# A change to a kernel

A Trainium2 kernel in raw Bass. Each change is traced through the code before it is run; then its result is given, and at the end why.

## The inputs

From the reference program:

~~~python
D_MODEL = 1024
BATCH = 1
SEQ = 256
DEPTH = 2
N_MIXERS = 2
N_RET_LAYERS = (DEPTH + 1) // 2
N_CONV_LAYERS = DEPTH // 2
RET_HEADS = D_MODEL // 256
RET_QK_DIM = D_MODEL // RET_HEADS
RET_V_DIM = 2 * D_MODEL // RET_HEADS
RET_CHUNK = 128
ROPE_BASE = 10000.0
CONV_WIDTH = 31
FF_DIM = 7 * D_MODEL // 2
N_EXPERTS = 8
TOP_K = 2
EPS = 1e-6
kernel_name = "hybrid_retention_conformer_moe"
_drawn_inputs = setup_inputs
def setup_inputs(seed: int = 0) -> dict:
    key = jax.random.key(seed)
    ks = jax.random.split(key, 20)
    f32 = jnp.float32
    D, F, E = D_MODEL, FF_DIM, N_EXPERTS
    ret_in = 2 * RET_HEADS * RET_QK_DIM + 2 * RET_HEADS * RET_V_DIM
    ret_v = RET_HEADS * RET_V_DIM
    def nrm(k, shape, fan_in):
        return jax.random.normal(k, shape, f32) * (fan_in ** -0.5)
    def gain(k, shape):
        return 1.0 + 0.02 * jax.random.normal(k, shape, f32)
    def bias(k, shape):
        return 0.02 * jax.random.normal(k, shape, f32)
    return {
        "x": jax.random.normal(ks[0], (BATCH, SEQ, D), f32),
        "positions": jnp.broadcast_to(jnp.arange(SEQ, dtype=jnp.int32)[None, :], (BATCH, SEQ)),
        "norm_mix_g": gain(ks[1], (DEPTH, D)),
        "norm_ffn_g": gain(ks[2], (DEPTH, D)),
        "final_norm_g": gain(ks[3], (D,)),
        "ret_w_in": nrm(ks[4], (N_RET_LAYERS, D, ret_in), D),
        "ret_w_out": nrm(ks[5], (N_RET_LAYERS, ret_v, D), ret_v),
        "conv_w_pw1": nrm(ks[6], (N_CONV_LAYERS, D, 2 * D), D),
        "conv_b_pw1": bias(ks[7], (N_CONV_LAYERS, 2 * D)),
        "conv_w_dw": nrm(ks[8], (N_CONV_LAYERS, CONV_WIDTH, D), CONV_WIDTH),
        "conv_b_dw": bias(ks[9], (N_CONV_LAYERS, D)),
        "conv_ln_g": gain(ks[10], (N_CONV_LAYERS, D)),
        "conv_ln_b": bias(ks[11], (N_CONV_LAYERS, D)),
        "conv_w_pw2": nrm(ks[12], (N_CONV_LAYERS, D, D), D),
        "conv_b_pw2": bias(ks[13], (N_CONV_LAYERS, D)),
        "ffn_w_gu": nrm(ks[14], (N_RET_LAYERS, D, 2 * F), D),
        "ffn_w_down": nrm(ks[15], (N_RET_LAYERS, F, D), F),
        "moe_w_router": nrm(ks[16], (N_CONV_LAYERS, D, E), D),
        "moe_w_gu": nrm(ks[17], (N_CONV_LAYERS, E, D, 2 * F), D),
        "moe_w_down": nrm(ks[18], (N_CONV_LAYERS, E, F, D), F),
    }
def setup_inputs(seed=0):
    import zlib
    import numpy as np
    out = dict(_drawn_inputs(seed))
    spreads = {}
    factors = {'final_norm_g': 9.07,
     'conv_b_pw1': 3.942,
     'conv_ln_g': 2.844,
     'conv_ln_b': 6.661,
     'conv_b_pw2': 4.827}
    for name, (base, spread) in spreads.items():
        noise = np.random.default_rng([zlib.crc32(name.encode()), seed]).standard_normal(out[name].shape)
        drawn = base * np.exp(spread * noise) if base else spread * noise
        out[name] = __import__('jax').numpy.asarray(drawn.astype(out[name].dtype))
    for name, factor in factors.items():
        out[name] = (out[name] * factor).astype(out[name].dtype)
    return out
~~~

## The kernel

This version passes the check below. Parts that the changes do not touch are left out, as marked.

~~~python
import numpy as np
import concourse.bass as bass
from concourse import mybir
from contextlib import ExitStack
SEQ, D, P = 256, 1024, 128
TILES = SEQ // P
HEADS, DQK, DV = 4, 256, 512
FF, NE = 3584, 8
TAPS = 31
EPS = 1e-6
BANK = 512
DC = D // P
RAW, SPLIT = 6, 3
BLK = 2048
STEPS = FF // BANK
STEP_BLOCKS = 6
# ... lines 17 to 20 left out
B_MOE = B_PW2 + 4
# ... lines 22 to 24 left out
MOE_BLOCKS = STEPS * STEP_BLOCKS
# ... lines 26 to 28 left out
SOLO, MAINS, SIDE = 3, 4, 7
B_MAIN = B_MOE + SOLO * MOE_BLOCKS
S_MAIN = STEPS + SOLO * STEPS
MIXED = 8
ROUND = STEPS + 2
def trunk(nc, x, positions, norm_mix_g, norm_ffn_g, final_norm_g, ret_w_in, ret_w_out, conv_w_pw1,
# ... lines 35 to 39 left out
    with ctx:
        ctx.enter_context(nc.allow_non_contiguous_dma(reason="small vectors"))
        cursor = [(nc.sbuf_base + 63) // 64 * 64]
        def at(name, shape, dt, where=None):
            size = int(np.prod(shape[1:])) * 4
            off = cursor[0] if where is None else where
            if where is None:
                cursor[0] += (size + 63) // 64 * 64
            assert off + size <= nc.sbuf_usable_end, (name, off + size)
            return nc.alloc_sbuf_tensor_at(name, shape, dt, offset=off)
# ... lines 50 to 52 left out
        res = at("res", [P, TILES, D], f32)
# ... lines 54 to 87 left out
        S = at("S", [P, 2, 384], f32, r_at + 8192)
# ... lines 89 to 102 left out
        conv_at = stage_at + 16384
# ... lines 104 to 110 left out
        warm = at("warm", [P, 2], f32, conv_at + 16384 + 9152 + 12288)
        diag = at("diag", [P, 8, P], f32, stage_at + 8192)
        zh = at("zh", [P, TILES, D], f32r, conv_at)
        zl = at("zl", [P, TILES, D], f32r, conv_at + 8192)
        hT32 = at("hT32", [P, DC, SEQ], f32, conv_at + 16384)
        m_at = conv_at + 24576
        yh = at("yh", [P, 2, D], f32r, m_at)
        yl = at("yl", [P, 2, D], f32r, m_at + 8192)
        onehot = at("onehot", [P, TILES, 2 * P], f32r, m_at + 16384)
        onehotT = at("onehotT", [P, 2, SEQ], f32r, m_at + 18432)
# ... lines 121 to 131 left out
        comb = at("comb", [P, TILES, NE + 1], f32, m_at + 23232)
# ... lines 133 to 136 left out
        z_rows = nc.dram_tensor("z_rows", (SEQ + 1, D), f32, kind="Internal").ap()
        table = nc.dram_tensor("slot_table", (2 * NE * P, 1), f32, kind="Internal").ap()
        by_slot = table.rearrange("(p n) o -> p (n o)", p=P)
        xg = at("xg", [P, 4, D], f32, conv_at)
# ... lines 141 to 145 left out
        both = at("both", [P, TILES], f32, m_at + 21760)
        cell = at("cell", [P, 2, TILES], f32, m_at + 21824)
        second = at("second", [P, 2, TILES], f32, m_at + 21888)
        address = at("address", [P, 2, TILES], i32, m_at + 21952)
# ... lines 150 to 155 stand in the diff
        side_hid = at("side_hid", [P, TILES, BANK], f32, conv_at + 4096)
        side_hT = at("side_hT", [P, 4, TILES, 2 * P], f32r, conv_at + 8192)
        side_onehot = at("side_onehot", [P, TILES, 2 * P], f32r, gains_at + 4096)
        side_onehotT = at("side_onehotT", [P, 2, SEQ], f32r, gains_at + 6144)
        X = [xx[:, :, 0, :], xx[:, :, 1, :], xb0, xb1]
        bank = [ctx.enter_context(nc.psum_tensor(f"bank{i}", [P, BANK], f32)) for i in range(8)]
        def sem(name):
            return ctx.enter_context(nc.semaphore(name))
# ... lines 164 to 166 left out
        pe_done = sem("pe_done")
# ... lines 168 to 196 left out
        res_done = sem("res_done")
# ... lines 198 to 255 left out
        gate1_out = sem("gate1_out")
        gate1_ps = sem("gate1_ps")
        onehot0_done = sem("onehot0_done")
        wr_done = sem("wr_done")
# ... lines 260 to 265 stand in the diff
        side_ohT_ps = sem("side_ohT_ps")
        side_ohT_done = sem("side_ohT_done")
        side_gather_ps = sem("side_gather_ps")
        side_silu_done = sem("side_silu_done")
# ... lines 270 to 280 left out
        yh_done = sem("yh_done")
        yl_done = sem("yl_done")
        scat_ps = sem("scat_ps")
# ... lines 284 to 289 left out
        DOWN = [[bank[4], bank[5]], [bank[6], bank[7]]]
        PE_TAPS = [(c, k) for c in range(VECTOR_CHUNKS, DC) for k in range(TAPS)]
        def pw1_bank(q):
            return 4 * ((q + 1) % 2)
        def taps_to(chunk):
            return sum(c <= chunk for c, k in PE_TAPS)
# ... lines 296 to 301 stand in the diff
        SIDE_ROWS = [b[:, :].rearrange("p (c t n) -> p c t n", c=2, t=2) for b in SCAT_SIDE]
        def need_of(eng, e):
            return eng.value_load(plan[0:1, 0, bass.ds(e + 1, 1)], min_val=0, max_val=3)
        def need_before(eng, e):
# ... lines 306 to 310 left out
        def _(sp):
            for t in range(TILES):
                sp.dma_start(res[:, t, :], x[0, t * P:(t + 1) * P, :]).then_inc(L[f"x{t}"], 16)
# ... lines 314 to 318 left out
            def cols(w, half, col):
# ... lines 320 to 322 left out
            for n in range(12):
                for half in range(2):
                    load(2 * n + half, cols(ret_w_in[0], half, n * BANK))
# ... lines 326 to 336 left out
            def gu(w, base, s, six=0):
                for half in range(2):
                    load(base + half, cols(w, half, s * BANK), six)
# ... lines 340 to 407 left out
            for t in range(TILES):
                for h in range(2):
                    sp.wait_ge(z_done, 16 + 2 * t + h + 1)
                    cols = slice(h * BANK, (h + 1) * BANK)
                    sp.dma_start(out[0, t * P:(t + 1) * P, cols], z[:, t, cols]).then_inc(out_done, 16)
            sp.wait_ge(out_done, 64)
        @block.gpsimd
        def _(pool):
# ... lines 416 to 432 left out
            nc.gpsimd.memset(onehotT[:, :, :].bitcast(f32), 0.0).then_inc(moe_set, 1)
            nc.gpsimd.memset(comb[:, :, 0:1], 0.0).then_inc(moe_set, 1)
            nc.gpsimd.memset(rk[:, 5, 0, :], 0.0).then_inc(moe_set, 1)
            nc.gpsimd.memset(fill[:, :], float(SEQ)).then_inc(fill_set, 1)
            nc.gpsimd.memset(tot[:, 0:1], 0.0).then_inc(yh_done, 2)
            nc.gpsimd.memset(tot[:, 1:2], 0.0).then_inc(yl_done, 2)
            nc.gpsimd.memset(tot[:, 2:3], 0.0).then_inc(scat_ps, 2)
# ... lines 440 to 443 left out
            def build_onehot(dst, place):
                for h in range(2):
                    for n in range(2 * TILES):
                        at_ = n % 2 * P + h * HALF
                        last = nc.gpsimd.tensor_scalar(dst[:, n // 2, at_:at_ + HALF], iota[:, h * HALF:(h + 1) * HALF],
                                                       slot[:, place, n, h:h + 1], None, ALU.is_equal)
# ... lines 450 to 469 left out
            own(nc.gpsimd.tensor_tensor(flat[1], flat[1], flat[0], ALU.subtract), 1)
# ... lines 471 to 473 left out
            def fetch(buffer, place, tile):
                return nc.gpsimd.indirect_dma_start(
                    out=xg[:, buffer, :], out_offset=None, in_=z_rows,
# ... lines 477 to 482 stand in the diff
                    pool.wait_ge(rows2_in, 16 * min(place - 1, SOLO - 1))
                fetch(0, place, 0).then_inc(rows_in, 16)
                if place < SOLO:
                    fetch(1, place, 1).then_inc(rows2_in, 16)
                build_onehot(onehot, place).then_inc(onehot_done, 1)
                if place == 1:
                    for t in range(2):
                        fetch(2 + t, SIDE, t).then_inc(side_rows_in, 16)
                    build_onehot(side_onehot, SIDE).then_inc(side_onehot_done, 1)
            root(4)
        @block.scalar
        def _(act):
# ... lines 495 to 502 left out
            def squares(k, tiles=range(TILES)):
                for t in tiles:
# ... lines 505 to 507 left out
                    else:
                        act.wait_ge(res_done, 2 * (k - 1 if k < 4 else k - 1 + NE) + t + 1)
                    dst = unread[:, t, :] if k == 1 else unread3[:, t, :] if k == 3 else z[:, t, :]
                    nc.scalar.activation(dst, res[:, t, :], ACT.Square, accum_out=ss[:, t:t + 1]).then_inc(ss_done, 1)
# ... lines 512 to 514 left out
            def hi(base, six=0):
                act.wait_ge(arrived[base % RAW], 16 * transfers(base) + 16 * six)
                if base >= SPLIT:
                    act.wait_ge(pe_done, base - SPLIT + 1 + 6 * six)
                nc.scalar.activation(whi[base % SPLIT][:, :], raw[base % RAW][:, :], ACT.Copy).then_inc(hi_done, 1)
            def xh_evac(k, tiles=range(TILES)):
                for t in tiles:
                    for q in range(2):
                        act.wait_ge(zT_done, 4 * k + 2 * t + q + 1)
                        nc.scalar.activation(xh[:, 4 * q:4 * q + 4, t, :],
                                             bank[2 * t + q][:, :].rearrange("p (c n) -> p c n", c=4),
                                             ACT.Copy).then_inc(xh_done, 1)
# ... lines 527 to 533 left out
            def vg(n):
                act.wait_ge(pe_done, 2 * n + 2)
# ... lines 536 to 541 left out
            for n in range(1, 12):
                hi(2 * n)
                hi(2 * n + 1)
                if n == 1:
                    act.wait_ge(small_ps, 1)
                    nc.scalar.activation(smallT[:, :], bank[4][:, 256:304], ACT.Copy).then_inc(small_sb, 1)
                    nc.scalar.activation(wdwT[:, :], bank[4][:, 0:248], ACT.Copy).then_inc(small_sb, 1)
# ... lines 549 to 556 left out
            for h in range(HEADS):
                act.wait_ge(qkT_done, 2 * h + 1)
                nc.scalar.activation(qT[:, 2 * h:2 * h + 2, :], bank[QKT[2 * h]][:, :].rearrange("p (c n) -> p c n", c=2),
                                     ACT.Copy).then_inc(qTc, 1)
# ... lines 561 to 566 left out
            def oTh_evac(h):
                for t in range(TILES):
                    act.wait_ge(oT_ps, 2 * h + t + 1)
                    nc.scalar.activation(oTh[:, 4 * h:4 * h + 4, t * P:(t + 1) * P],
                                         bank[6 + t][:, :].rearrange("p (c n) -> p c n", c=4), ACT.Copy).then_inc(oTh_done, 1)
# ... lines 572 to 593 left out
            def silu(s, before, tiles, scaled=False):
                act.wait_ge(pe_done, before)
# ... lines 596 to 644 left out
            def gate_sigmoid(q):
                act.wait_ge(pe_done, B_PW1 + 2 * q + 2)
# ... lines 647 to 685 left out
            for t in range(TILES):
                act.wait_ge(lnr_done, 1)
                nc.scalar.activation(diag[:, t, :], ident, ACT.Copy, scale=lnv[:, 1, t:t + 1]).then_inc(lnd_done, 1)
            for c in range(DC):
# ... lines 690 to 692 left out
                nc.scalar.activation(xh[:, c, :, :], y[:, c, :].rearrange("p (t n) -> p t n", t=TILES), ACT.Copy).then_inc(vh_done, 1)
# ... lines 694 to 696 left out
            for t in range(TILES):
# ... lines 698 to 700 left out
                nc.scalar.activation(hT32[:, 0:4, t * P:(t + 1) * P],
                                     bank[2 * t][:, :].rearrange("p (c n) -> p c n", c=4), ACT.Copy).then_inc(hT32_done, 1)
# ... lines 703 to 731 left out
            def y_hi(used):
                act.wait_ge(pe_done, used)
                for n in range(2):
                    nc.scalar.activation(yh[:, 0, n * BANK:(n + 1) * BANK], DOWN[0][n][:, :], ACT.Copy).then_inc(yh_done, 1)
            def y_hi2(used):
                act.wait_ge(pe_done, used)
# ... lines 738 to 763 left out
            def gate_out(s, before):
                act.wait_ge(pe_done, before)
                act.wait_ge(hid_done, 2 * s)
                act.wait_ge(hT_ps, 2 * s)
                nc.scalar.activation(gate_in, bank[0][:, :], ACT.Copy).then_inc(silu_done, 1)
            def up_out(before):
                act.wait_ge(pe_done, before)
                nc.scalar.activation(up_in, bank[2][:, :], ACT.Copy).then_inc(hid_done, 1)
# ... lines 772 to 775 left out
            def hidT_hi(s):
                act.wait_ge(hid_done, 2 * s)
                nc.scalar.activation(hT[:, :, 0, HALF:P], hidT, ACT.Copy).then_inc(hTh_done, 1)
# ... lines 779 to 802 left out
            def side_gates_out(before):
                act.wait_ge(pe_done, before)
                nc.scalar.activation(side_hid[:, 1, :], SIDE_BANKS[1][:, :], ACT.Copy).then_inc(gate1_out, 1)
# ... lines 806 to 858 left out
            def plain_step(s, kind, six):
                base = B_MAIN + 28
                hidden_hi(s, kind)
                for j in range(2, 5):
                    hi(base + j, six)
                gates(s, base + 2 + 6 * six, kind)
                hi(base + 5, six)
                hi(base + 6, six)
                ups(s, base + 4 + 6 * six, kind)
                hi(base + 7, six)
            def side_y_hi():
                act.wait_ge(side_done, 1)
                act.wait_ge(tile1_free, 2 * MAINS)
                for n in range(2):
                    nc.scalar.activation(yh[:, 0, n * BANK:(n + 1) * BANK], SIDE_DOWN[0][n][:, :], ACT.Copy).then_inc(yh_done, 1)
                nc.scalar.activation(yh[:, 1, :], acc[:, :], ACT.Copy).then_inc(side_yh_done, 1)
# ... lines 875 to 883 left out
            def main_onehotT_out(i):
                act.wait_ge(ohT_ps, i + SOLO + 1)
                nc.scalar.activation(onehotT[:, 0, :], bank[3][:, 0:SEQ], ACT.Copy).then_inc(ohT_done, 1)
            xh_gathered(0)
            act.wait_ge(zl_done, 2)
            for t in range(TILES):
                nc.scalar.activation(z[:, t, :], z[:, t, :], ACT.Copy, scale=rstd[:, t:t + 1]).then_inc(zn_done, 1)
# ... lines 891 to 913 left out
            with act.If(need_of(act, SOLO) < 1):
                gate_out(S_MAIN, B_MAIN + 2)
# ... lines 916 to 918 left out
                gate_silu(S_MAIN)
            with act.Else():
                silu(S_MAIN, B_MAIN + 2, 1)
# ... lines 922 to 924 left out
            nc.scalar.activation(onehotT[:, 0, :], bank[5][:, 0:SEQ], ACT.Copy).then_inc(ohT_done, 1)
            act.wait_ge(side_ohT_ps, 1)
            nc.scalar.activation(side_onehotT[:, :, :], bank[4][:, :].rearrange("p (s n) -> p s n", s=2),
                                 ACT.Copy).then_inc(side_ohT_done, 1)
            act.wait_ge(side_gather_ps, 1)
            for q in range(4):
                for t, xb in enumerate((xb0, xb1)):
                    nc.scalar.activation(xb[:, 2 * q:2 * q + 2, 0:P], SIDE_ROWS[q][:, :, t, :],
                                         ACT.Copy).then_inc(side_xh_done, 1)
            with act.Fori(0, MAINS - 1) as i:
# ... lines 935 to 944 left out
                y_hi(B_MAIN + 54 + 6 * six)
# ... lines 946 to 950 left out
                    next_main(i, FULL)
            main_onehotT_out(MAINS - 1)
            with act.If(need_of(act, SOLO + MAINS - 1) < 1):
# ... lines 954 to 960 stand in the diff
            seq = [0]
            def own(ins):
                seq[0] += 1
                ins.then_inc(dve_seq, 1)
                dve.wait_ge(dve_seq, seq[0])
            def lo(base, six=0):
                dve.wait_ge(hi_done, base + 1 + 6 * six)
                nc.vector.tensor_tensor(wlo[base % SPLIT][:, :], raw[base % RAW][:, :],
                                        whi[base % SPLIT][:, :].bitcast(f32), ALU.subtract).then_inc(lo_done, 1)
            def mean_square(k, t):
                dve.wait_ge(ss_done, 2 * k + t + 1)
                nc.vector.tensor_scalar(ms[:, t:t + 1], ss[:, t:t + 1], 1.0 / D, EPS, ALU.mult, ALU.add).then_inc(ms_done, 1)
            def normalise(k, t, halves=(0, 1)):
                dve.wait_ge(L[f"gain{k}"], 16)
                dve.wait_ge(rstd_done, 2 * k + t + 1)
                for h in halves:
                    cols = slice(h * BANK, (h + 1) * BANK)
                    nc.vector.scalar_tensor_tensor(z[:, t, cols], res[:, t, cols], rstd[:, t:t + 1],
                                                   gains[:, k % 2, cols], ALU.mult, ALU.mult).then_inc(z_done, 1)
# ... lines 980 to 985 left out
            def xl_evac(k, tiles=range(TILES)):
                for t in tiles:
                    for q in range(2):
                        dve.wait_ge(xh_done, 4 * k + 2 * t + q + 1)
                        nc.vector.tensor_tensor(xl[:, 4 * q:4 * q + 4, t, :],
                                                bank[2 * t + q][:, :].rearrange("p (c n) -> p c n", c=4),
                                                xh[:, 4 * q:4 * q + 4, t, :].bitcast(f32),
                                                ALU.subtract).then_inc(xl_done, 1)
            def normalise_first(t):
                dve.wait_ge(gain_ps, 1)
                dve.wait_ge(rstd_done, t + 1)
                for h in range(2):
                    cols = slice(h * BANK, (h + 1) * BANK)
                    nc.vector.scalar_tensor_tensor(z[:, t, cols], res[:, t, cols], rstd[:, t:t + 1],
# ... lines 1000 to 1029 left out
            def rope(n):
                dve.wait_ge(pe_done, 2 * n + 2)
# ... lines 1032 to 1066 left out
            def head(h):
# ... lines 1068 to 1076 left out
                for t in range(TILES):
                    m = 2 * h + t
                    nc.vector.scalar_tensor_tensor(o[:, h, t, :], bank[OB[h] + t][:, :], mv[:, m, 0:1], sg[:, h, t, :],
                                                   ALU.subtract, ALU.mult).then_inc(o_free, 1)
            def oTl_evac(h):
                for t in range(TILES):
                    dve.wait_ge(oTh_done, 2 * h + t + 1)
                    nc.vector.tensor_tensor(oTl[:, 4 * h:4 * h + 4, t * P:(t + 1) * P],
                                            bank[6 + t][:, :].rearrange("p (c n) -> p c n", c=4),
                                            oTh[:, 4 * h:4 * h + 4, t * P:(t + 1) * P].bitcast(f32),
                                            ALU.subtract).then_inc(oTl_done, 1)
# ... lines 1088 to 1106 left out
            def residual(n, used, banks=DOWN):
                for t in range(TILES):
                    if t == 0:
                        dve.wait_ge(half_down, n)
                    else:
                        dve.wait_ge(pe_done, used)
                    for h in range(2):
                        cols = slice(h * BANK, (h + 1) * BANK)
                        last = nc.vector.tensor_tensor(res[:, t, cols], banks[t][h][:, :], res[:, t, cols], ALU.add)
                    last.then_inc(res_done, 1)
# ... lines 1117 to 1121 left out
            def add_banks(t, banks):
                for h in range(2):
                    cols = slice(h * BANK, (h + 1) * BANK)
                    last = nc.vector.tensor_tensor(res[:, t, cols], banks[t][h][:, :], res[:, t, cols], ALU.add)
                last.then_inc(res_done, 1)
            def times_gain(k, t):
                dve.wait_ge(L[f"gain{k}"], 16)
                dve.wait_ge(res_done, 2 * k - 1 + t)
                for h in range(2):
                    cols = slice(h * BANK, (h + 1) * BANK)
                    nc.vector.tensor_tensor(z[:, t, cols], res[:, t, cols], gains[:, k % 2, cols], ALU.mult).then_inc(z_done, 1)
# ... lines 1133 to 1136 left out
            dve.wait_ge(pe_done, B_FFN)
# ... lines 1138 to 1143 left out
            def hidden_scaled(s, used):
                dve.wait_ge(pe_done, used)
# ... lines 1146 to 1150 left out
            def hidden(s, used, tiles):
                dve.wait_ge(pe_done, used)
# ... lines 1153 to 1169 left out
            def vl(c):
                dve.wait_ge(vh_done, c + 1)
                nc.vector.tensor_tensor(xl[:, c, :, :], y[:, c, :].rearrange("p (t n) -> p t n", t=TILES),
                                        xh[:, c, :, :].bitcast(f32), ALU.subtract).then_inc(vl_done, 1)
# ... lines 1174 to 1322 left out
            nc.vector.tensor_scalar(planf[:, 3, :], planf[:, 0, :], -float(HALF), HALF - 1.0, ALU.mult,
                                    ALU.add).then_inc(res_done, 2)
# ... lines 1325 to 1328 left out
            for t in range(TILES):
                place = rk[:, 5, t, :]
# ... lines 1331 to 1343 left out
            for t in range(TILES):
                dve.wait_ge(zh_done, t + 1)
                nc.vector.scalar_tensor_tensor(zl[:, t, :], z[:, t, :], rstd[:, t:t + 1], zh[:, t, :].bitcast(f32),
                                               ALU.mult, ALU.subtract).then_inc(zl_done, 1)
# ... lines 1348 to 1354 left out
            def xl_gathered(e, banks=bank):
                for q in range(2):
                    dve.wait_ge(xeh_done, 2 * e + q + 1)
                    nc.vector.tensor_tensor(xl[:, 4 * q:4 * q + 4, 0, :], banks[q][:, :].rearrange("p (c n) -> p c n", c=4),
                                                   xh[:, 4 * q:4 * q + 4, 0, :].bitcast(f32), ALU.subtract).then_inc(xel_done, 1)
# ... lines 1360 to 1378 left out
            def later_slots():
# ... lines 1380 to 1386 left out
                for t in range(TILES):
                    place = sorted4[:, t, 1:NE]
# ... lines 1389 to 1417 left out
            def y_lo(e):
                for n in range(2):
                    dve.wait_ge(yh_done, 2 * e + n + 1)
                    cols = slice(n * BANK, (n + 1) * BANK)
                    nc.vector.tensor_tensor(yl[:, 0, cols], DOWN[0][n][:, :], yh[:, 0, cols].bitcast(f32),
                                            ALU.subtract).then_inc(yl_done, 1)
            def y_lo2(n2):
                dve.wait_ge(y2h_done, n2 + 1)
                for n in range(2):
                    cols = slice(n * BANK, (n + 1) * BANK)
                    last = nc.vector.tensor_tensor(yl[:, 1, cols], DOWN[1][n][:, :], yh[:, 1, cols].bitcast(f32), ALU.subtract)
                last.then_inc(y2l_done, 1)
            def accumulate(e, banks=SCAT, share_at=None, halves=(0, 1)):
                for n in halves:
                    dve.wait_ge(scat_ps, 2 * e + n + 1)
                    for t in range(TILES):
                        cols = slice(n * BANK, (n + 1) * BANK)
                        last = nc.vector.scalar_tensor_tensor(res[:, t, cols], banks[2 * t + n][:, :],
                                                              comb[:, t, bass.ds(e if share_at is None else share_at, 1)],
                                                              res[:, t, cols],
                                                              ALU.mult, ALU.add)
                        if n == 1:
                            last.then_inc(res_done, 1)
                return last
# ... lines 1442 to 1467 left out
            def hidT_lo(s):
                dve.wait_ge(hTh_done, s)
                nc.vector.tensor_tensor(hT[:, :, 0, P:P + HALF], hidT, hT[:, :, 0, HALF:P].bitcast(f32),
                                        ALU.subtract).then_inc(hTl_done, 1)
            def expert_few(e):
                six, done = STEPS * e, STEPS * e + STEPS
                with dve.If(e > 0):
                    y_lo(e)
                    lo(B_MOE + 2, six)
                    lo(B_MOE + 3, six)
                    accumulate(e)
# ... lines 1479 to 1481 left out
                with dve.Fori(0, STEPS - 1) as i:
# ... lines 1483 to 1491 left out
            def hidden_lo(s, kind):
                if kind == FEW:
                    hidT_lo(s)
                else:
                    hTl_evac(s, 1)
            def side_hidden(n, used):
                dve.wait_ge(pe_done, used)
# ... lines 1499 to 1502 left out
            def side_hT_lo(n):
                dve.wait_ge(side_hTh_done, n)
                for t in range(TILES):
                    last = nc.vector.tensor_tensor(side_hT[:, :, t, P:2 * P],
                                                   SIDE_BANKS[t][:, :].rearrange("p (c n) -> p c n", c=4),
# ... lines 1508 to 1513 stand in the diff
                    last = nc.vector.tensor_tensor(acc[:, cols], SIDE_DOWN[1][h][:, :], acc[:, cols], ALU.add)
                last.then_inc(tile1_free, 1)
            def mixed_steps(i, w, kind):
# ... lines 1517 to 1523 stand in the diff
                        lo(b + j, six)
                    if k == 2:
                        side_hT_lo(n)
# ... lines 1527 to 1529 left out
                    lo(b + 6, six)
                    lo(b + 7, six)
                    if kind == FEW:
# ... lines 1533 to 1543 stand in the diff
                    hidden(s, B_MAIN + 58 + 6 * six, 1)
                lo(B_MAIN + 58, six)
# ... lines 1546 to 1554 stand in the diff
                    hidden(s, base + 4 + 6 * six, 1)
# ... lines 1556 to 1562 stand in the diff
                    cols = slice(n * BANK, (n + 1) * BANK)
                    nc.vector.tensor_tensor(yl[:, 0, cols], SIDE_DOWN[0][n][:, :], yh[:, 0, cols].bitcast(f32),
                                            ALU.subtract).then_inc(yl_done, 1)
                dve.wait_ge(side_yh_done, 1)
                nc.vector.tensor_tensor(yl[:, 1, :], acc[:, :], yh[:, 1, :].bitcast(f32), ALU.subtract).then_inc(side_yl_done, 1)
# ... lines 1568 to 1579 stand in the diff
                nc.vector.tensor_scalar(doubled[:, :, 1], sorted4[:, 2, :], P + HALF + 0.5, None, ALU.is_lt)
                nc.vector.tensor_scalar(twice[:, :], iota[:, 0:NE], 2.0, 1.0, ALU.mult, ALU.add)
                nc.vector.reduce_sum(token[:, 2:3], earlier, AX.X)
                own(nc.vector.tensor_scalar(mark[:, :, :], ranks, 0.5, None, ALU.is_gt))
# ... lines 1584 to 1588 left out
                own(nc.vector.tensor_tensor(cell[:, 1, :], both[:, :], cell[:, 0, :], ALU.subtract))
# ... lines 1590 to 1601 left out
            with dve.Fori(0, SOLO) as e:
# ... lines 1603 to 1610 left out
                lo(B_MOE + MOE_BLOCKS, STEPS * e)
                xl_gathered(e + 1)
                lo(B_MOE + MOE_BLOCKS + 1, STEPS * e)
                with dve.If(need > 1):
                    y_lo2(wide_before(dve, e))
            y_lo(SOLO)
# ... lines 1617 to 1623 stand in the diff
                lo(B_MAIN + 5)
            with dve.Else():
                hidden(S_MAIN, B_MAIN + 4, 1)
                lo(B_MAIN + 4)
                lo(B_MAIN + 5)
            for q in range(4):
                dve.wait_ge(side_xh_done, 2 * q + 2)
                for t, xb in enumerate((xb0, xb1)):
                    last = nc.vector.tensor_tensor(xb[:, 2 * q:2 * q + 2, P:2 * P], SIDE_ROWS[q][:, :, t, :],
                                                   xb[:, 2 * q:2 * q + 2, 0:P].bitcast(f32), ALU.subtract)
                if q % 2:
                    last.then_inc(tile1_free if q == 3 else side_xl_done, 1)
            with dve.Fori(0, MAINS - 1) as i:
# ... lines 1637 to 1644 left out
                y_lo(i + SOLO + 1)
                lo(B_MAIN + 56, six)
                accumulate(i + SOLO + 1, SCAT_MAIN, halves=(0,))
                lo(B_MAIN + 57, six)
                accumulate(i + SOLO + 1, SCAT_MAIN, halves=(1,))
                with dve.If(need_of(dve, i + SOLO + 1) < 1):
                    next_main(i, FEW)
                with dve.Else():
                    next_main(i, FULL)
            with dve.If(need_of(dve, SOLO + MAINS - 1) < 1):
# ... lines 1655 to 1663 stand in the diff
            def columns_hi(base, dst, half, t, kind):
                for c in range(4):
                    kc, wh = 4 * half + c, whi[base % SPLIT][:, c * BANK:(c + 1) * BANK]
                    if kind == HALF_FULL:
# ... lines 1668 to 1677 left out
            def columns(base, acc, half, ready=None, tiles=TILES, six=0):
                pe.wait_ge(hi_done, base + 1 + 6 * six)
                for t in range(tiles):
                    if ready is not None:
                        pe.wait_ge(xl_done, ready + 2 * t + 2)
                    columns_hi(base, acc[t], half, t, FULL)
                    if t == 0:
                        pe.wait_ge(lo_done, base + 1 + 6 * six)
                    last = columns_lo(base, acc[t], half, t, FULL)
                last.then_inc(pe_done, 1)
            def rows(base, ah, al, first_chunk, start, stop, six=0, banks=DOWN):
                pe.wait_ge(hi_done, base + 1 + 6 * six)
                slot_ = base % SPLIT
                for t in range(TILES):
                    for c in range(2):
                        kc = first_chunk + c
                        for n in range(2):
                            wh = whi[slot_][:, c * D + n * BANK:c * D + (n + 1) * BANK]
# ... lines 1696 to 1699 left out
                    for c in range(2):
                        for n in range(2):
                            wl = wlo[slot_][:, c * D + n * BANK:c * D + (n + 1) * BANK]
# ... lines 1703 to 1706 left out
                last.then_inc(pe_done, 1)
# ... lines 1708 to 1713 left out
            def expert_gates(base, half, need, six):
                pe.wait_ge(hi_done, base + 1 + 6 * six)
                with pe.If(need < 1):
                    block_columns(base, bank[0], half, 0, HALF_FULL, six).then_inc(pe_done, 1)
                with pe.Else():
                    with pe.If(need > 1):
                        block_columns(base, bank[1], half, 1, FULL, six)
                    block_columns(base, bank[0], half, 0, FULL, six).then_inc(pe_done, 1)
            def expert_ups(base, half, need, six):
                pe.wait_ge(hi_done, base + 1 + 6 * six)
                with pe.If(need < 1):
                    block_columns(base, bank[2], half, 0, HALF_FULL, six).then_inc(pe_done, 1)
                with pe.Else():
# ... lines 1727 to 1731 left out
                    block_columns(base, bank[2], half, 0, FULL, six).then_inc(pe_done, 1)
# ... lines 1733 to 1754 left out
            def expert_rows(base, first_chunk, stop, need, six):
                pe.wait_ge(hi_done, base + 1 + 6 * six)
                with pe.If(need < 1):
                    block_rows(base, first_chunk, stop, 0, HALF_FULL, six).then_inc(pe_done, 1)
                with pe.Else():
# ... lines 1760 to 1764 left out
                    block_rows(base, first_chunk, stop, 0, FULL, six).then_inc(pe_done, 1)
# ... lines 1766 to 1937 left out
            def channels(q, half):
                base = B_PW1 + 2 * q + half
                acc = [bank[pw1_bank(q) + m][:, 0:SEQ].rearrange("p (t n) -> p t n", t=TILES) for m in range(4)]
# ... lines 1941 to 2093 left out
            def scatter(e, tiles, banks=SCAT, back=onehotT, halves=(0, 1)):
                for n in halves:
                    cols = slice(n * BANK, (n + 1) * BANK)
                    pe.wait_ge(yl_done, 2 * e + n + 1)
                    for t in range(TILES):
                        for s in range(tiles):
                            dst, where = banks[2 * t + n][:, :], back[:, s, t * P:(t + 1) * P]
                            nc.tensor.matmul(dst, where, yh[:, s, cols], start=s == 0, stop=False)
                            last = nc.tensor.matmul(dst, where, yl[:, s, cols], start=False, stop=s == tiles - 1)
                    last.then_inc(scat_ps, 1)
# ... lines 2104 to 2114 left out
            def opening_gates(e, need):
                six = STEPS * e
                for half in range(2):
# ... lines 2118 to 2120 left out
                    with pe.If(need < 1):
                        block_columns(base, bank[0], half, 0, HALF_FULL, six).then_inc(pe_done, 1)
                    with pe.Else():
                        with pe.If(need > 1):
                            block_columns(base, bank[0], half, 0, FULL, six)
                        with pe.Else():
                            block_columns(base, bank[0], half, 0, FULL, six).then_inc(pe_done, 1)
            def expert(e, need):
# ... lines 2129 to 2136 left out
                with pe.If(e > 0):
                    pe.wait_ge(yl_done, 2 * e + 1)
                    scatter_before(e)
                with pe.If(need > 1):
                    pe.wait_ge(xel2_done, wide_before(pe, e) + 1)
                    gates_first(1, six).then_inc(pe_done, 2)
# ... lines 2143 to 2146 left out
                pe.wait_ge(res_done, 2 * e + 8)
# ... lines 2148 to 2185 left out
            def main_columns(base, dst, half, need, six):
                pe.wait_ge(hi_done, base + 1 + 6 * six)
                with pe.If(need < 1):
                    block_columns(base, dst, half, 0, HALF_FULL, six).then_inc(pe_done, 1)
                with pe.Else():
                    block_columns(base, dst, half, 0, FULL, six).then_inc(pe_done, 1)
# ... lines 2192 to 2198 left out
            def main_rows(base, first_chunk, stop, need, six):
                pe.wait_ge(hi_done, base + 1 + 6 * six)
                with pe.If(need < 1):
                    block_rows(base, first_chunk, stop, 0, HALF_FULL, six).then_inc(pe_done, 1)
                with pe.Else():
                    block_rows(base, first_chunk, stop, 0, FULL, six).then_inc(pe_done, 1)
# ... lines 2205 to 2220 left out
            def side_columns(base, half, need, six):
# ... lines 2222 to 2226 left out
                block_columns(base, SIDE_BANKS[0], half, 2, FULL, six).then_inc(pe_done, 1)
# ... lines 2228 to 2240 left out
            def side_rows(base, r, need, six):
# ... lines 2242 to 2250 left out
                block_rows(base, 2 * r, False, 0, FULL, six, SIDE_DOWN, False, side_hT).then_inc(pe_done, 1)
# ... lines 2252 to 2282 left out
            def next_main(i, need):
# ... lines 2284 to 2298 left out
                pe.wait_ge(res_done, 2 * e + 8)
                clear(DOWN[0])
# ... lines 2301 to 2308 left out
            pe.wait_ge(yl_done, 2 * SOLO + 1)
            scatter_before(SOLO)
            pe.wait_ge(hTl_done, S_MAIN)
            main_ups(B_MAIN, S_MAIN, need, 0)
            pe.wait_ge(res_done, 2 * SOLO + 8)
# ... lines 2314 to 2317 left out
            main_turn(S_MAIN, need)
# ... lines 2319 to 2321 left out
            clear(DOWN[0])
            side_need = need_of(pe, SIDE)
            for i in range(MAINS - 1):
# ... lines 2325 to 2328 left out
                else:
                    with pe.Fori(0, 2) as w:
# ... lines 2331 to 2334 left out
            nothing(bank[6])
            nothing(bank[7]).then_inc(side_done, 1)
            six, s = ROUND * (MAINS - 1), S_MAIN + STEPS * (MAINS - 1)
# ... lines 2338 to 2349 stand in the diff
    mats = np.zeros((P, 6, P), f)
    mats[:, 0] = np.eye(P)
    mats[:, 1] = i[:, None] < i[None, :]
    mats[:, 2] = 1
    mats[:, 3] = i[None, :]
    mats[:, 5] = 1.0 / D
# ... lines 2356 to 2373 left out
def kernel(**inputs):
# ... lines 2375 to 2382 left out
    args.append(nc.dram_tensor("out_h", (1, SEQ, D), mybir.dt.float32, kind="ExternalOutput").ap())
# ... lines 2384 to 2386 left out
~~~

## The check

Each version is built for the chip and then run in the instruction-level simulator with its race detector on. The run must end, and the outputs must be finite and agree with the reference within bounds. A version can fail by a data race, a semaphore race, a deadlock, NaN or inf, wrong values, a read of memory that it has not written, or a refusal by the build. The simulator fills memory that was never written with NaN and refuses most reads of bytes that still belong to an earlier tile.

## Change 1, to the kernel above

~~~diff
--- before.py
+++ after.py
@@ -150,6 +150,8 @@
         doubled = at("doubled", [P, NE, 2], f32, m_at + 22016)
         low = at("low", [P, NE, 2], f32, m_at + 22080)
         folded = at("folded", [P, NE, 2], f32, m_at + 22144)
+        last_yh = at("last_yh", [P, D], f32r, conv_at + 8192)
+        last_yl = at("last_yl", [P, D], f32r, conv_at + 12288)
         xb0 = at("xb0", [P, DC, 2 * P], f32r, conv_at + 16384)
         xb1 = at("xb1", [P, DC, 2 * P], f32r, z_at)
         acc = at("acc", [P, D], f32, m_at + 12288)
@@ -260,6 +262,7 @@
         lgT_ps = sem("lgT_ps")
         lgT_done = sem("lgT_done")
         tile1_done = sem("tile1_done")
+        acc_set = sem("acc_set")
         side_done = sem("side_done")
         order_done = sem("order_done")
         side_onehot_done = sem("side_onehot_done")
@@ -296,6 +299,7 @@
         SCAT = bank[4:8]
         SCAT_MAIN = [bank[1], bank[4], bank[3], bank[5]]
         ROWS_MAIN = [bank[0], bank[2]]
+        SCAT_LAST = [bank[0], bank[2], bank[4], bank[5]]
         SIDE_BANKS = [bank[1], bank[3]]
         SIDE_DOWN = [[bank[6], bank[7]], [bank[1], bank[3]]]
         SCAT_SIDE = [bank[6], bank[7], bank[1], bank[3]]
@@ -477,6 +481,9 @@
                     in_offset=bass.IndirectOffsetOnAxis(ap=row_of[:, place, tile:tile + 1], axis=0))
             pool.wait_ge(z_stored, 32)
             for place in range(1, SIDE):
+                if place == SOLO + 1:
+                    pool.wait_ge(scat_ps, 2 * SOLO + 2)
+                    nc.gpsimd.memset(acc[:, :], 0.0).then_inc(acc_set, 1)
                 pool.wait_ge(ohT_ps, place)
                 if place > 1:
                     pool.wait_ge(rows_in, 16 * (place - 1))
@@ -954,7 +961,9 @@
                 last_round(FEW)
             with act.Else():
                 last_round(FULL)
-            y_hi(B_MOE + MOE_BLOCKS * NE)
+            act.wait_ge(pe_done, B_MOE + MOE_BLOCKS * NE)
+            for n in range(2):
+                nc.scalar.activation(last_yh[:, n * BANK:(n + 1) * BANK], DOWN[0][n][:, :], ACT.Copy).then_inc(yh_done, 1)
             squares(4)
         @block.vector
         def _(dve):
@@ -1508,6 +1517,7 @@
                                                    side_hT[:, :, t, 0:P].bitcast(f32), ALU.subtract)
                 last.then_inc(side_hTl_done, 1)
             def side_sum(n):
+                dve.wait_ge(acc_set, 1)
                 dve.wait_ge(tile1_done, n)
                 for h in range(2):
                     cols = slice(h * BANK, (h + 1) * BANK)
@@ -1517,7 +1527,8 @@
                 six, s, n = ROUND * i + 4 * w, S_MAIN + STEPS * i + 3 * w, 2 * i + w + 1
                 for k in range(3):
                     b = B_MAIN + 4 + MIXED * k
-                    hidden_lo(s + k + 1, kind)
+                    if k:
+                        hidden_lo(s + k + 1, kind)
                     if k == 2:
                         side_hidden(n, b + 6 * six)
                     for j in range(2, 5):
@@ -1533,11 +1544,12 @@
                         hidT_product(s + k + 1)
                     lo(b + 8, six)
                     lo(b + 9, six)
+                hidden_lo(s + 4, kind)
                 side_sum(n)
             def main_round(i, kind):
+                hidden_lo(S_MAIN + STEPS * i + 1, kind)
                 with dve.Fori(0, 2) as w:
                     mixed_steps(i, w, kind)
-                hidden_lo(S_MAIN + STEPS * (i + 1), kind)
             def next_main(i, kind):
                 six, s = ROUND * i, S_MAIN + STEPS * (i + 1)
                 if kind == FULL:
@@ -1546,9 +1558,8 @@
                 if kind == FEW:
                     hidT_product(s)
                 lo(B_MAIN + 59, six)
-            def plain_step(s, kind, six):
+            def plain_step(s, kind, six, last=False):
                 base = B_MAIN + 28
-                hidden_lo(s, kind)
                 for j in range(2, 6):
                     lo(base + j, six)
                 if kind == FULL:
@@ -1556,7 +1567,11 @@
                 lo(base + 6, six)
                 if kind == FEW:
                     hidT_product(s)
+                if last:
+                    hidden_lo(s + 1, kind)
                 lo(base + 7, six)
+                if not last:
+                    hidden_lo(s + 1, kind)
             def side_y_lo():
                 for n in range(2):
                     dve.wait_ge(yh_done, 2 * SIDE + n + 1)
@@ -1568,12 +1583,12 @@
             def last_round(kind):
                 i = MAINS - 1
                 six, s = ROUND * i, S_MAIN + STEPS * i
+                hidden_lo(s + 1, kind)
                 mixed_steps(i, 0, kind)
                 plain_step(s + 4, kind, six)
                 side_y_lo()
-                with dve.Fori(1, 3) as j:
-                    plain_step(s + 4 + j, kind, six + j)
-                hidden_lo(s + STEPS, kind)
+                plain_step(s + 5, kind, six + 1)
+                plain_step(s + 6, kind, six + 2, True)
             def row_addresses():
                 ranks = sorted4[:, 0:TILES, :]
                 nc.vector.tensor_scalar(doubled[:, :, 0], sorted4[:, 2, :], HALF + 0.5, None, ALU.is_lt)
@@ -1617,7 +1632,6 @@
             lo(B_MAIN + 2)
             lo(B_MAIN + 3)
             accumulate(SOLO)
-            nc.vector.memset(acc[:, :], 0.0)
             with dve.If(need_of(dve, SOLO) < 1):
                 lo(B_MAIN + 4)
                 hidT_product(S_MAIN)
@@ -1655,9 +1669,21 @@
                 last_round(FEW)
             with dve.Else():
                 last_round(FULL)
-            accumulate(SIDE, SCAT_SIDE, NE)
-            y_lo(NE)
-            accumulate(NE, SCAT, NE - 1)
+            accumulate(SIDE, SCAT_SIDE, NE, (0,))
+            for n in range(2):
+                dve.wait_ge(yh_done, 2 * NE + n + 1)
+                cols = slice(n * BANK, (n + 1) * BANK)
+                nc.vector.tensor_tensor(last_yl[:, cols], DOWN[0][n][:, :], last_yh[:, cols].bitcast(f32),
+                                        ALU.subtract).then_inc(yl_done, 1)
+            accumulate(SIDE, SCAT_SIDE, NE, (1,))
+            dve.wait_ge(res_done, 2 * SIDE + 8)
+            for t in range(TILES):
+                dve.wait_ge(scat_ps, 2 * NE + t + 1)
+                for n in range(2):
+                    cols = slice(n * BANK, (n + 1) * BANK)
+                    last = nc.vector.scalar_tensor_tensor(res[:, t, cols], SCAT_LAST[2 * t + n][:, :],
+                                                          comb[:, t, NE - 1:NE], res[:, t, cols], ALU.mult, ALU.add)
+                last.then_inc(res_done, 1)
             norm(4)
         @block.tensor
         def _(pe):
@@ -2338,12 +2364,18 @@
             with pe.Fori(0, 3) as j:
                 main_step(B_MAIN + 28, s + 4 + j, need, six + j)
             pe.wait_ge(side_yl_done, 1)
-            scatter(SIDE, 2, SCAT_SIDE, side_onehotT)
+            scatter(SIDE, 2, SCAT_SIDE, side_onehotT, (0,))
             pe.wait_ge(hTl_done, s + STEPS)
             main_rows(B_MAIN + 46, 0, False, need, six)
             main_rows(B_MAIN + 47, 2, True, need, six)
-            pe.wait_ge(res_done, 2 * SIDE + 8)
-            scatter(NE, 1)
+            scatter(SIDE, 2, SCAT_SIDE, side_onehotT, (1,))
+            for t in range(TILES):
+                for n in range(2):
+                    dst, cols = SCAT_LAST[2 * t + n][:, :], slice(n * BANK, (n + 1) * BANK)
+                    pe.wait_ge(yl_done, 2 * NE + n + 1 if t == 0 else 2 * NE + 2)
+                    nc.tensor.matmul(dst, onehotT[:, 0, t * P:(t + 1) * P], last_yh[:, cols], start=True, stop=False)
+                    last = nc.tensor.matmul(dst, onehotT[:, 0, t * P:(t + 1) * P], last_yl[:, cols], start=False, stop=True)
+                last.then_inc(scat_ps, 1)
 def constants():
     f = np.float32
     i = np.arange(P)
~~~

### Trace

1. Hunks in order.
- Adds `last_yh` (conv_at+8192, 4096 B) and `last_yl` (conv_at+12288, 4096 B), both at fixed offsets.
- Adds semaphore `acc_set`.
- Adds `SCAT_LAST` = banks 0, 2, 4, 5.
- GpSimd, at place 4: waits `scat_ps` 8, clears `acc`, increments `acc_set`.
- ScalarE: the last `y_hi` becomes two copies of banks 4, 5 into `last_yh`.
- `side_sum` waits `acc_set`.
- `mixed_steps`, `main_round`, `plain_step`, `last_round`: the `hidden_lo` calls move.
- VectorE's `acc` memset is removed.
- VectorE tail: side accumulation is split by halves, `last_yl` is made in between, and the last sum reads `SCAT_LAST` tile by tile.
- TensorE tail: side scatter is split around the last rows; the `res_done` wait goes; the last scatter is written out.

2. Buffers. `side_hT` is 4·2·256·4 = 8192 B at conv_at+8192, exactly the two new buffers. `xg` buffers 2 and 3 lie there too, as does `zl`. Can the new writes hit a live one? `last_yh` is written after `act.wait_ge(pe_done, B_MOE + MOE_BLOCKS * NE)`, which follows the final rows block. All side rows precede it in TensorE's queue, and the Trainium skill's TensorE page says matmuls complete in program order. `last_yl` is written after `yh_done` 17 or 18, so later still. Main fetches after place 2 use only buffer 0, conv_at to +4096. Closed for the printed occupants; lines 104–110, 121–131 and 141–145 are left out.

3. Clearing `acc`. `acc` is at m_at+12288, and `yl` is at m_at+8192 with 4096 B per s, so `acc` is `yl[:, 1, :]`. Does GpSimd clear it while the scatter for expert 2 still reads it? That scatter is `scatter_before(SOLO)`. The count starts at 2 from the `tot` memset and reaches 2·3+2 = 8 on the second half of that scatter. The new wait is for 8, the value the old memset stood behind through `accumulate(SOLO)`. Earlier `y_lo2` writes precede the scatter that reads them. GpSimd memset into SBUF is legal.

4. Does waiting at place 4 close a cycle? GpSimd has by then issued places 1 to 3 and the side gather at place 1. `scatter_before(SOLO)` needs the hidden work of expert 2 and `yl_done`, plus the one-hot of an earlier place. Place 4 feeds the second main expert, which opens afterwards in `next_main`. No cycle. First reader of `acc`: `side_sum(1)`, after `dve.wait_ge(acc_set, 1)`; the count goes 0 to 1 once and is never cleared in the printed lines. `side_y_hi` reads `acc` after `tile1_free` 8: seven side sums plus one from the `xb` evacuation. Closed.

5. `hidden_lo` sequence. Round i, before: S+7i+1..6 at the heads, then S+7(i+1). After: `hidden_lo(S_MAIN + STEPS * i + 1, kind)`; w=0 gives +2, +3, +4; w=1 gives +5, +6, +7. Middle round i=1: S+8, then S+9..11, S+12..14. Last round: s+1; mixed gives s+2..s+4; `plain_step(s+4)` ends with s+5; `plain_step(s+5)` with s+6; the last with s+7. Each index occurs once and in order, so `hTl_done` reaches `s + STEPS`. The `six` values six, six+1, six+2 match the old loop.

6. Can an earlier `hidden_lo` wait on something later in VectorE's queue? `hidden_lo(s+4)` now precedes `side_sum(n)`. It needs the transposed hidden of the step just finished and ScalarE's high half. `side_sum` gives `tile1_free`, which TensorE needs to reuse banks 1 and 3. The deciding TensorE lines (2205–2282) are left out. In the opening, printed order is `main_ups` then `main_turn(S_MAIN, need)`, the turn closing the step. Under that order the turn does not need the next side columns, so nothing printed makes a cycle. A small doubt remains.

7. `hidden_lo(s+5)` now precedes `side_y_lo`. ScalarE's `side_y_hi` needs `side_done` and `tile1_free` 8; the eighth increment is `side_sum(7)` inside the mixed steps, already issued. TensorE needs `side_yl_done` only after its three plain steps. No cycle whichever side of `side_y_hi` ScalarE does its high half.

8. Last plain step: `hidden_lo(s+7)` precedes `lo` of block 28+12+7 = 47. TensorE's last rows are 46 and 47, after `hTl_done`. `lo(46)` is issued before, and block 45's `lo` too. ScalarE's `hi(47)` needs `pe_done` for block 44, whose `lo` is earlier. No cycle. Is a write to `hT` less protected? `lo(47)` waited only on `hi_done`; `hidden_lo` depends on ScalarE's `hTh_done`, and ScalarE's printed `plain_step` issues `hi(base + 7, six)` before the next hidden copy. Nothing lost.

9. TensorE tail. `scatter(SIDE, …, (0,))` writes banks 6 and 1, after `side_yl_done`, which follows VectorE's reads of 6, 7 and of `acc`. `scat_ps` becomes 15. Rows 46, 47 accumulate in banks 4, 5, separate banks. Half 1 writes 7 and 3; `scat_ps` 16. `yh`/`yl` stay intact because the last expert has its own buffers. `side_onehotT` at gains_at+6144 lies in gain slot 1; gain 4 uses `k % 2` = 0.

10. Last scatter. Banks 0 and 2 held the last gates, ups or transposes; their readers finish before `hTl_done` `s + STEPS`, waited earlier on TensorE. Banks 4, 5: t=1 waits `yl_done` 18, after both VectorE subtractions, each following ScalarE's copy. The removed `res_done` wait guarded banks 6, 7 from the old `SCAT`; these are no longer reused. While t=1 writes 4 and 5, VectorE reads 0 and 2: no PSUM bank collision. Each bank gets start=True then stop=True. `onehotT` reaches the scatter through ScalarE's queue (`main_onehotT_out` before `last_yh`), `yh_done`, and `yl_done`. Operands are f32r with one PSUM input per VectorE instruction, as needed.

11. Counts. `yh_done`: 16 after the side pair, 17 and 18 after. `yl_done` the same. `scat_ps` 17, 18 match `2 * NE + t + 1`. `accumulate(SIDE, …, (1,))` brings `res_done` to 22, and `dve.wait_ge(res_done, 2 * SIDE + 8)` waits exactly that before `res` is read again on the same engine; the Trainium skill's VectorE page says such a read needs a semaphore. The last sum gives 23 and 24, and `squares(4)` waits 2·11+t+1 = 23, 24. VectorE waits on `yh_done` 17 between the halves; ScalarE needs only the rows, whose `lo` are issued. No deadlock. `comb` columns NE and NE−1 are unchanged, so values agree.

12. Weighing: no fault follows from the printed lines. The riskiest new access is the GpSimd clear of `acc` over `yl[:, 1, :]`, closed by `pool.wait_ge(scat_ps, 2 * SOLO + 2)` on one side and `dve.wait_ge(acc_set, 1)` on the other. The remaining doubt is the left-out TensorE order around `tile1_free` and unprinted buffers in the reused range. The forecast is a pass.

Verdict before the run: it passes the check (chance of passing: 80 in 100).

### Result

The version passed the check. It also gave the right result on a Trainium2 chip.

## Why change 1 passed

A near version failed with a data race:

~~~text
RaceCondition: Single-core race (core 0)
READ(res_61) without proper synchronization with prior op WRITE(res_61) which is DVE instruction #1081, but this READ is only synchronized with DVE instructions through #1080.
[cut]
~~~

From that version to this one:

~~~diff
--- before.py
+++ after.py
@@ -1677,4 +1677,5 @@
                                         ALU.subtract).then_inc(yl_done, 1)
             accumulate(SIDE, SCAT_SIDE, NE, (1,))
+            dve.wait_ge(res_done, 2 * SIDE + 8)
             for t in range(TILES):
                 dve.wait_ge(scat_ps, 2 * NE + t + 1)
~~~

The place most easily broken is the last sum into `res`. Before the change, TensorE held the last scatter behind `pe.wait_ge(res_done, 2 * SIDE + 8)`. So `accumulate(NE, SCAT, NE - 1)`, which waited for `scat_ps`, was ordered after the side sum's writes.

The change removes that wait. The last scatter now depends on `yl_done` 17 and 18, and VectorE raises both before `accumulate(SIDE, SCAT_SIDE, NE, (1,))`. Its `scat_ps` 17 and 18 therefore say nothing about the half-1 writes of `res`. What orders them is `dve.wait_ge(res_done, 2 * SIDE + 8)`, that is 22, which both half-1 increments must reach. The half-0 writes are covered through the later `last_yl` subtraction, `yl_done` and `scat_ps`.

The near version differs by this one line. Its message says a READ of `res_61` was ordered only through DVE instruction #1080, while #1081 wrote `res_61`. Likely #1081 is the tile-0 half-1 sum and the reader is the last sum's `res[:, t, cols]`; the message does not print their code.

The rule comes from the message and from the Trainium skill's VectorE page: program order on VectorE does not make a read after a write safe. This version also gave the right result on the chip; the near version's behaviour there is not run.

The trace in hindsight. The forecast was right. Step 11 decided it: it requires `res_done` 22 before `res` is read again on VectorE, and the near version fails without that line. Recounted: `scat_ps` 16 after the side pair, then 17 and 18; `res_done` 22, then 23 and 24, which `squares(4)` waits for.

Step 12 names the `acc` clear as the riskiest access; the near run instead exercised the line that step 11 had closed.

Step 2 rested partly on left-out buffer declarations, and step 6 on left-out TensorE lines around `tile1_free`. The pass settles those doubts for the check: no hang and no clash was found.

To carry over. When a change drops a TensorE wait that also ordered two VectorE updates of the same tile, check whether the remaining semaphore chain covers the earlier update's last writes. If its increments come from before those writes, VectorE needs a wait that covers them, as here, or an explicit drain.
